# A change to a kernel

A Trainium2 kernel in Tile. Each change is traced through the code before it is run; then its result is given, and at the end why.

## The inputs

From the reference program:

~~~python
D_MODEL = 1024
BATCH = 1
SEQ = 512
DEPTH = 2
GRID_W = 64
CTX_LEN = 256
MIX_WIDTH = D_MODEL
F_GROUPS = 4
F_CH = MIX_WIDTH // 2 // F_GROUPS
F_WIDTH = F_GROUPS * F_CH
H_DIFF = 4
DH = MIX_WIDTH // 2 // H_DIFF // 2
DV = 2 * DH
QK_WIDTH = H_DIFF * 2 * DH
ATT_WIDTH = H_DIFF * DV
F0 = 0
Q0 = F0 + F_WIDTH
K0 = Q0 + QK_WIDTH
V0 = K0 + QK_WIDTH
G0 = V0 + ATT_WIDTH
EVEN_IN = G0 + MIX_WIDTH
CONV_WIDTH = MIX_WIDTH
CONV_K = 3
ODD_IN = 4 * CONV_WIDTH
N_EVEN = (DEPTH + 1) // 2
N_ODD = DEPTH // 2
ROPE_BASE = 10000.0
Q_BLOCK = 128
EPS = 1e-6
ATTN_SCALE = DH ** -0.5
HEAD_DIM = 64
A_HEADS = 8
A_KV = 2
B_HEADS = 8
B_KV = 2
C_HEADS = 16
D_FF = 2816
WINDOW = 128
NA_KH = 8
NA_KW = 16
ROPE_THETA = 10000.0
EVEN_IN_2 = (A_HEADS + 2 * A_KV + B_HEADS + 2 * B_KV) * HEAD_DIM
EVEN_OUT = (A_HEADS + B_HEADS) * HEAD_DIM
ODD_IN_2 = 3 * C_HEADS * HEAD_DIM
ODD_OUT = C_HEADS * HEAD_DIM
NEG_INF = -1e30
_drawn_inputs = setup_inputs
def setup_inputs(seed=0):
    out = dict(first_inputs(seed))
    for name, value in second_inputs(seed + 1).items():
        if name != "x":
            out[name + "_2"] = value
    return out
def setup_inputs(seed=0):
    import zlib
    import numpy as np
    out = dict(_drawn_inputs(seed))
    spreads = {}
    factors = {'even_q_norm': 8.0,
     'even_k_norm': 8.0,
     'even_lambda_q1': 8.0,
     'even_subln': 6.927,
     'mix_norm_2': 2.692,
     'a_q_norm_2': 8.0,
     'a_k_norm_2': 8.0,
     'b_sink_2': 64.0,
     'c_rel_bias_2': 7.107}
    for name, (base, spread) in spreads.items():
        noise = np.random.default_rng([zlib.crc32(name.encode()), seed]).standard_normal(out[name].shape)
        drawn = base * np.exp(spread * noise) if base else spread * noise
        out[name] = __import__('jax').numpy.asarray(drawn.astype(out[name].dtype))
    for name, factor in factors.items():
        out[name] = (out[name] * factor).astype(out[name].dtype)
    return out
~~~

## The kernel

This version passes the check below. Parts that the changes do not touch are left out, as marked.

~~~python
import math
from contextlib import ExitStack
from itertools import chain
import numpy as np
import concourse.bass as bass
import concourse.tile as tile
from concourse import mybir
F32 = mybir.dt.float32
F32R = mybir.dt.float32r
I32 = mybir.dt.int32
AF = mybir.ActivationFunctionType
ALU = mybir.AluOpType
# ... lines 13 to 16 left out
S = 512
SC = 256
GRID_W = 64
def f32(ap):
    return ap.bitcast(F32)
class Kernel:
# ... lines 23 to 28 left out
        self.filler = iter(())
        self.xs = []
    def pool(self, es, name, bufs=1, **k):
        if "space" not in k:
            k["reuse_waits"] = "tile"
        return es.enter_context(self.tc.tile_pool(name=name, bufs=bufs, **k))
    def P2(self, name="p2"):
        return self.pp.tile([128, 1024], F32, tag="p", name=name, bufs=2)
    def PQ(self, name):
        return self.pq.tile([128, 1024], F32, tag="q", name=name, bufs=1)
# ... lines 39 to 49 left out
        return self.pp.tile([128, S], F32, tag="s", name=name, bufs=1)
    def PX(self, name):
        self.turn ^= 1
        return self.pp.tile([128, S], F32, tag="gs"[self.turn], name=name, bufs=1)
    def chunk(self, src, n=1024, eng=None):
        nc = self.nc
        eng = eng or nc.vector
        raw = self.wp.tile([128, 1024], F32, tag="raw", name="raw", bufs=3)
        nc.sync.dma_start(raw[:, :n], src)
        h = self.wp.tile([128, 1024], F32R, tag="wh", name="wh", bufs=3)
        lo = self.wp.tile([128, 1024], F32R, tag="wl", name="wl", bufs=3)
        nc.scalar.copy(h[:, :n], raw[:, :n])
        eng.tensor_tensor(lo[:, :n], raw[:, :n], f32(h[:, :n]), ALU.subtract)
        return h, lo
    def mm3g(self, ps, ah, al, bh, bl, start, stop):
        t = self.nc.tensor
        t.matmul(ps, ah, bh, start=start, stop=False)
        yield
        t.matmul(ps, ah, bl, start=False, stop=False)
        yield
        t.matmul(ps, al, bh, start=False, stop=stop)
        yield
    def mm3(self, *a):
        for _ in self.mm3g(*a):
            pass
    def fill(self, n):
        for _ in range(n):
            next(self.filler, None)
    def drain(self):
        for _ in self.filler:
            pass
    def rsqrt(self, pool, out, v, scale, tag, act=False):
        nc = self.nc
        shape = [int(s) for s in out.shape]
# ... lines 84 to 107 left out
    def setup(self):
        nc, ctx = self.nc, self.ctx
        self.cp = self.pool(ctx, "const")
        self.pp = self.pool(ctx, "psum", bufs=4, space=PSUM)
        self.pq, self.n_pq, self.pq_stack = None, 0, ctx.enter_context(ExitStack())
        self.q_banks()
        self.wp = self.pool(ctx, "weights", bufs=3)
        self.npool = self.pool(ctx, "norm")
        cp = self.cp
        self.cols = cp.tile([128, 161], F32, name="cols")
        nc.sync.dma_start(self.cols, self.d["cols"])
        self.ones = cp.tile([128, 128], F32, name="ones")
# ... lines 120 to 122 left out
        self.ident = self.load_const(cp, "ident", (128, 128))
        self.adc = cp.tile([128, 96], F32, name="adc")
        self.lam = cp.tile([128, 1], F32, name="lam")
    def X(self, m):
        return self.xs[m // 4][:, m % 4]
    def x_half(self, i):
# ... lines 129 to 131 left out
        self.xs.append(t)
    def col(self, i):
        return self.cols[:, i:i + 1]
    def norm_tiles(self):
        xh = self.npool.tile([128, 8, S], F32R, tag="xh", name="xh")
        xl = self.npool.tile([128, 8, S], F32R, tag="xl", name="xl")
        return xh, xl
    def sumsq(self, acc, src, m, eng=None):
        nc = self.nc
        if m == 0:
            nc.scalar.activation(acc, src, AF.Square)
        else:
            sq = self.npool.tile([128, S], F32, tag="sq", name="sq", bufs=2)
            w = int(src.shape[-1])
            nc.scalar.activation(sq[:, :w], src, AF.Square)
            (eng or nc.gpsimd).tensor_tensor(acc, acc, sq[:, :w], ALU.add)
    def norm_in(self, g0):
        nc = self.nc
        xh, xl = self.norm_tiles()
        acc = self.npool.tile([128, S], F32, tag="acc", name="acc")
        def one(m):
            g = self.col(g0 + m)
            x = self.X(m)
            nc.scalar.activation(xh[:, m], x, AF.Identity, scale=g)
# ... lines 156 to 169 stand in the diff
        return r
    def norm_cols(self, pool, acc, n, scale, tag, act=False, ps=None):
        nc = self.nc
        ps = ps or self.P1("ps_c")
# ... lines 174 to 188 stand in the diff
    def norm_R(self, acc, n=S, scale=1.0 / 1024.0, r=None):
        if r is None:
            r = self.norm_cols(self.npool, acc, n, scale, "rn")
        return self.norm_bcast(self.norm_diag(r, n), n)
    def ffn(self, f, xh, xl, acc, nxt, permute=False):
        nc = self.nc
        gu, dn = self.d["ffn_gu"], self.d["ffn_dn"]
        with ExitStack() as es:
            ap = self.pool(es, f"act{f}")
            ah = ap.tile([128, 22, S], F32R, name="ah")
            al = ap.tile([128, 22, S], F32R, name="al")
            for j in range(22):
                ps = self.P3("gu")
                for part in range(2):
                    wh, wl = self.chunk(gu[f, j, part])
                    for k in range(8):
                        s = slice(k * 128, k * 128 + 128)
                        self.mm3(ps[:, part * S:part * S + S], wh[:, s], wl[:, s], xh[:, k], xl[:, k], k == 0, k == 7)
                if j == 0:
                    Rb = self.norm_R(acc)[:, None, :].to_broadcast([128, 2, S])
# ... lines 209 to 212 left out
                nc.scalar.copy(ah[:, j], gs[:, 1])
                nc.vector.tensor_tensor(al[:, j], gs[:, 1], f32(ah[:, j]), ALU.subtract)
            for m in range(8):
                ps = self.PX("dn")
                for c, n in ((0, 8), (8, 8), (16, 6)):
                    wh, wl = self.chunk(dn[f, m][:, c * 128:(c + n) * 128], n * 128)
# ... lines 219 to 221 left out
                if permute:
                    xn = ap.tile([128, 8, 8, 8], F32, tag="perm", name="perm")
# ... lines 224 to 231 left out
    def _layer0(self):
# ... lines 233 to 236 left out
        ch = cc.tile([128, 8, SC], F32R, name="ch")
        cl = cc.tile([128, 8, SC], F32R, name="cl")
        xh, xl = self.norm_tiles()
# ... lines 240 to 249 left out
        with ExitStack() as es:
# ... lines 251 to 256 left out
            def project_u():
                raw = []
# ... lines 259 to 261 left out
            def project_q():
                raw = []
                yield from self.l0_project(2, raw, xh, xl)
                st["q"] = self.l0_evac(re, raw, "qr")
            def project_v():
                raw = []
# ... lines 268 to 279 left out
            self.drain()
            qr = st["q"]
            self.filler = project_v()
            uh, ul = st["u"]
            dh, dl = qs("dh"), qs("dl")
            wh, wl = self.l0_dft_tables(dh, dl)
            for g in range(4):
                self.fill(2)
# ... lines 288 to 290 left out
                self.fill(14)
                self.l0_dft_channels(wh, wl, ab, fo[:, g])
                if g == 0:
                    self.ada_out(0)
                    self.ada_acc(ra, 1)
            q1, q2 = [None, None], [None, None]
            for half in range(2):
                q1[half], q2[half] = qs("q1"), qs("q2")
            for i in range(4):
                hl = self.l0_post(re, qr[:, i], rs[:, i], tabs, i, True)
                if i == 1:
                    self.ada_out(1)
                    self.ada_acc(ra, 2)
                for half in range(2):
                    maps = range(4 * half, 4 * half + 4)
# ... lines 306 to 312 stand in the diff
        with ExitStack() as es:
            rf = self.pool(es, "l0attn")
            yh, yl, head = self.l0_attention(rf, q1, q2, ks, st["v"], xh, xl, fo, qs, gate_w)
        self.x_half(1)
        right_b.close()
        acc = self.l0_out(yh, yl, head)
        right.close()
        return acc
    def l0_start(self, rc, xh, xl, ch, cl, raw):
        nc, d = self.nc, self.d
        sc = self.cp.tile([128, 8, 2], F32, name="silu_c")
        nc.scalar.activation(sc, self.cols[:, 64:80].rearrange("p (k v) -> p k v", v=2), AF.Silu)
# ... lines 325 to 330 left out
        def load(i):
            w = rc.tile([128, 8, S], F32, tag="adw", name="adw", bufs=3)
            for k in range(0, 8, 2):
                nc.sync.dma_start(w[:, k:k + 2], d["ada0"][i, :, k:k + 2])
            ada.append(w)
        def params(i):
            pr = self.pp.tile([128, S], F32, tag="g", name="ada", bufs=1)
            for k in range(8):
                nc.tensor.matmul(pr[0:2], sc[:, k], ada[i][:, k], start=k == 0, stop=k == 7)
                if k == 7:
                    rows = rc.tile([2, S], F32, tag="rows", name="rows", bufs=2)
                    nc.scalar.copy(rows, pr[0:2])
                    ada[i] = rows
                yield
        def columns(i):
            rows = ada[i]
            pt = self.P1("adat")
            for j in range(4):
                nc.tensor.transpose(pt[:, 2 * j:2 * j + 2], rows[:, j * 128:j * 128 + 128], self.ident[0:2, 0:2])
            for m in (2 * i, 2 * i + 1):
                o = m % 2 * 4
                nc.vector.tensor_tensor(mod[:, m], pt[:, o:o + 4].rearrange("p (s v) -> p s v", v=2),
                                        self.cols[:, 16 + m:32 + m:8, None].to_broadcast([128, 2, 2]), ALU.add)
                nc.vector.tensor_scalar(G[:, m], mod[:, m, 1], 1.0, self.col(m), ALU.add, ALU.mult)
        def modulation(i):
# ... lines 356 to 415 stand in the diff
        ps = self.pp.tile([128, S], F32, tag=tag, name="adar", bufs=1)
        for j in range(4):
            nc.tensor.matmul(ps[:, j:j + 1], self.ada_sums[:, j * 128:j * 128 + 128], self.one_col, start=True, stop=True)
        g = slice(group * 4, group * 4 + 4)
        nc.vector.tensor_tensor(self.adc[:, g], ps[:, 0:4], self.cols[:, 32 + group * 4:36 + group * 4], ALU.add)
# ... lines 421 to 436 stand in the diff
                for n, (ah, al, i) in enumerate(toks):
                    t = slice(i * 128, i * 128 + 128)
                    yield from self.mm3g(ps[n // 2][:, (n % 2) * 512:(n % 2) * 512 + 512], ah[:, kk, t], al[:, kk, t],
                                         wh[:, s], wl[:, s], kk == 0, kk == 7)
    def l0_evac(self, pool, raw, name):
        out = pool.tile([128, 2 * len(raw), S], F32, tag="l0raw", name=name)
        for i, ps in enumerate(raw):
            self.evac(out[:, 2 * i:2 * i + 2], ps[:, :].rearrange("p (a c) -> p a c", a=2))
        return out
    def l0_evac_split(self, raw, h, lo):
        nc = self.nc
        for i, ps in enumerate(raw):
            v = ps[:, :].rearrange("p (a c) -> p a c", a=2)
            t = slice(2 * i, 2 * i + 2)
            nc.scalar.copy(h[:, t], v)
            nc.vector.tensor_tensor(lo[:, t], v, f32(h[:, t]), ALU.subtract)
    def rope_tables(self, pool, g0):
# ... lines 454 to 458 left out
        tabs = [self.npool.tile([128, 2, 4, 64], F32, tag="R", name="tabq"),
                self.npool.tile([128, 2, 4, 64], F32, tag="sq", name="tabk", bufs=2)]
# ... lines 461 to 466 left out
    def head_rs(self, pool, raw, nt, nh):
        nc = self.nc
        ss = pool.tile([128, 6, 8], F32, tag="ss", name="ss")
        step = 3 if nt == 6 else 2
        for i in range(0, nt, step):
            sq = pool.tile([128, 1536], F32, tag="hl", name="sqh", bufs=2)
# ... lines 473 to 478 left out
    def rope(self, pool, xs, cos, sin, eng=None):
# ... lines 480 to 483 left out
        for n, (x, c, s) in enumerate(zip(xs, cos, sin)):
            shape = [int(v) for v in x.shape]
# ... lines 486 to 503 left out
    def token_split(self, pool, y, nh, both, bufs=2):
# ... lines 505 to 530 left out
    def l0_dft_tables(self, dh, dl):
        nc, d = self.nc, self.d
        for i in range(2):
            raw = self.wp.tile([128, 1024], F32, tag="raw", name="raw", bufs=3)
# ... lines 535 to 541 left out
        ps = self.PX("dft1")
# ... lines 543 to 546 left out
        A = ps[:, :].rearrange("p (a n) -> p a n", a=2)
# ... lines 548 to 565 left out
    def l0_attention(self, rf, q1, q2, ks, v, xh, xl, fo, qs, gate_w):
        nc, d = self.nc, self.d
        NK = SC + S
        st, head = {}, []
        yh, yl = [None, None], [None, None]
# ... lines 571 to 589 left out
        def combine(u):
# ... lines 591 to 595 left out
            nc.vector.scalar_tensor_tensor(p0, p0, sm[:, 2:3], p1, ALU.mult, ALU.subtract)
        def transposed(u):
            p = st.pop(("p", u, 0))
            if u % 2 == 0:
                st["a", u // 2] = rf.tile([128, 6, 256], F32, tag="at", name="at", bufs=2)
            at = st["a", u // 2]
            pt = self.PQ("at")
            for kt in range(6):
                nc.tensor.transpose(pt[:, kt * 128:kt * 128 + 128], p[:, kt * 128:kt * 128 + 128], self.ident)
            nc.scalar.copy(at[:, :, u % 2 * 128:u % 2 * 128 + 128], pt[:, 0:NK].rearrange("p (k q) -> p k q", k=6))
        def values(pair):
            h, qp = divmod(pair, 2)
            at = st.pop(("a", pair))
            po = self.P1("av")
            for kt in range(6):
                nc.tensor.matmul(po[:, 0:256], v[:, kt, h * 128:h * 128 + 128], at[:, kt], start=kt == 0, stop=kt == 5)
                if kt % 2:
                    yield
            o = rf.tile([128, 256], F32, tag="o", name="o", bufs=2)
            nc.scalar.copy(o, po[:, 0:256])
            sq = rf.tile([128, 256], F32, tag="osq", name="osq")
            nc.scalar.activation(sq, po[:, 0:256], AF.Square)
# ... lines 618 to 624 stand in the diff
            R = self.norm_bcast(st.pop(("dg", pair)), 256)
            yy = y[:, h, qp * 256:qp * 256 + 256]
            nc.vector.scalar_tensor_tensor(o, o, self.sub4, R[:, :256], ALU.mult, ALU.mult)
            nc.vector.tensor_tensor(yy, yy, o, ALU.mult)
        def split(half, m, src):
# ... lines 630 to 636 stand in the diff
                ps = self.pp.tile([128, S], F32, tag="g", name="gate", bufs=1)
                wh, wl = w
                if n < 7:
                    w = self.chunk(d["w_g0"][order[n + 1]], eng=nc.gpsimd)
                for k in range(8):
                    s = slice(k * 128, k * 128 + 128)
                    yield from self.mm3g(ps, wh[:, s], wl[:, s], xh[:, k], xl[:, k], k == 0, k == 7)
                sg = self.npool.tile([128, S], F32, tag="sq", name="sg", bufs=2) if m < 4 else y[:, m - 4]
                with self.tc.high_priority():
                    nc.scalar.activation(sg, ps, AF.Tanh, scale=0.5)
                    nc.vector.scalar_tensor_tensor(sg, sg, 1.0, ps, ALU.add, ALU.mult)
                if m < 4:
# ... lines 649 to 668 stand in the diff
                for m in range(2):
                    split(1, m, y[:, m])
                self.filler = out()
                self.fill(9)
            if s < 16 and not even and 0 <= pair - 1:
                subln(pair - 1)
            if s >= 16 and even:
                subln(pair - 1)
            if s == 16:
                split(1, 2, y[:, 2])
            if s in (1, 6, 11):
                self.ada_out(2 + s // 5)
            if s in (2, 7, 12):
                self.ada_acc(rf, 3 + s // 5)
            if s == 17:
                self.ada_out(5)
            av = values(pair) if even and 0 <= pair < 8 else iter(())
# ... lines 686 to 689 left out
            self.fill(fills[0])
            next(av, None)
            if not even and 0 <= pair < 8:
                subln_rows(pair)
            if 0 <= s - 2 < 16:
                transposed(s - 2)
            self.fill(fills[1])
            next(av, None)
            if s < 16:
                scores(s, 1)
            next(av, None)
            self.fill(fills[2])
            next(av, None)
        self.drain()
        split(1, 3, y[:, 3])
        return yh, yl, head
# ... lines 706 to 749 stand in the diff
                    for part in range(2):
                        wh, wl = self.chunk(d["w_in1"][j, 2 * pair + part])
                        for k in range(8):
                            s = slice(k * 128, k * 128 + 128)
                            self.mm3(p[:, part * S:part * S + S], wh[:, s], wl[:, s], xh[:, k], xl[:, k], k == 0, k == 7)
                    ps.append(p)
                u = us[j % 2]
                cg = lp.tile([128, S], F32, tag="cg", name="cg", bufs=2)
                nc.scalar.copy(cg, ps[0][:, 0:S])
                nc.vector.tensor_tensor(u[:, 1:S + 1], cg, ps[0][:, S:2 * S], ALU.mult)
                w = [self.col(81 + 3 * j + t) for t in range(3)]
                cv = lp.tile([128, S], F32, tag="cvs", name="cvs", bufs=2)
                nc.vector.tensor_scalar(cv, u[:, 0:S], w[0], None, ALU.mult)
                nc.vector.scalar_tensor_tensor(cv, u[:, 1:S + 1], w[1], cv, ALU.mult, ALU.add)
                nc.vector.scalar_tensor_tensor(cv, u[:, 2:S + 2], w[2], cv, ALU.mult, ALU.add)
                sg = lp.tile([128, S], F32, tag="sgc", name="sgc", bufs=2)
# ... lines 766 to 768 left out
                nc.scalar.copy(yh[:, j], cv)
                nc.vector.tensor_tensor(yl[:, j], cv, f32(yh[:, j]), ALU.subtract)
            nxt = self.norm_in(105)
            self.w_out(d["w_out1"], lambda k: (yh[:, k], yl[:, k]), lambda m: self.adc[:, 24 + m:25 + m], nxt[3])
        return nxt
    def w_out(self, w, y, gate, one):
        nc = self.nc
        for m in range(8):
            ps = self.P3("wo")
            wh, wl = self.chunk(w[m])
# ... lines 779 to 784 left out
    def even(self, xh, xl, acc):
        with self.tc.manual_schedule(engines={mybir.EngineType.PE}):
            return self._even(xh, xl, acc)
    def _even(self, xh, xl, acc):
        nc, d = self.nc, self.d
        es = ExitStack()
# ... lines 791 to 793 left out
        rb = self.npool.tile([128, 2, 4, 64], F32, tag="sq", name="rope1", bufs=2)
# ... lines 795 to 810 left out
            out = ep.tile([128, S], F32, tag="raw", name="rawh", bufs=2)
# ... lines 812 to 815 left out
        def head_norm(v, nh):
            sq = ep.tile([128, 2, 4, 64], F32, tag="t1", name="sqh", bufs=2)
# ... lines 818 to 823 left out
        def post(kind, hf, tp, ps):
            tt = slice(2 * tp, 2 * tp + 2)
            cols = slice(tp * 256, tp * 256 + 256)
# ... lines 827 to 834 left out
            raw = scaled(ps, r[1] if kind == "qb" else r[0], tp)
# ... lines 836 to 881 left out
        for n in range(10):
# ... lines 883 to 886 left out
            self.drain()
        mask = self.npool.tile([128, S], F32, tag="acc", name="mask")
        nc.sync.dma_start(mask[:, 0:384], d["win_mask"])
        self.filler = chain(*(unit(n, *units[n]) for n in (10, 11)))
        qq = [qs[i] for i in (("qa", 0), ("qa", 1), ("qb", 0), ("qb", 1))]
        nxt = self.even_attention(ep, qq, kk, vv, mask, sink, turns[8:10], slot)
# ... lines 893 to 895 left out
    def even_attention(self, ep, qs, kk, vv, mask, sink, turns, slot):
        nc, d = self.nc, self.d
        st = {}
# ... lines 899 to 907 left out
        def scores(u):
# ... lines 909 to 912 left out
            for i in range(2):
                n = 2 * qp + i
                lo, hi = span(u, i)
# ... lines 916 to 920 left out
            with self.tc.high_priority():
                if u < 16:
                    nc.vector.tensor_reduce(sm[:, 0:2], ps[:, :].rearrange("p (a k) -> p a k", a=2), AX.X, ALU.max, negate=True)
                    src = [ps[:, 0:S], ps[:, S:2 * S]]
                else:
                    for i in range(2):
                        n = 2 * qp + i
                        lo, hi = span(u, i)
# ... lines 929 to 934 left out
                    src = [p[:, 0, 0:(span(u, 0)[1] - span(u, 0)[0]) * 128], p[:, 1, 0:(span(u, 1)[1] - span(u, 1)[0]) * 128]]
# ... lines 936 to 948 left out
        def turn(u):
# ... lines 950 to 952 left out
            todo = [(i, (kb - span(u, i)[0]) * 128) for kb, qq in blocks(u) for i in qq]
            for n in range(0, len(todo), 4):
# ... lines 955 to 958 left out
                src, dst = slice(0, len(part) * 128), slice(n * 128, (n + len(part)) * 128)
# ... lines 960 to 962 left out
        def values(u):
# ... lines 964 to 978 left out
            e, pair = hd % 2, hd // 2
            if hd % 4 == 0:
                outs.append(slot("o"))
            oo = outs[pair // 2][:, pair % 2]
            if e == 0:
                st["of"] = self.npool.tile([128, S], F32, tag="dg", name="o")
            o = st["of"]
            lo = ep.tile([64, S], F32, tag="raw", name="avlo", bufs=2)
            nc.scalar.copy(lo, po[64:128])
            nc.vector.tensor_tensor(o[64 * e:64 * e + 64], po[0:64], lo, ALU.add)
            if e == 1:
                nc.scalar.copy(oo[:, 0], o)
                nc.vector.tensor_tensor(oo[:, 1], o, f32(oo[:, 0]), ALU.subtract)
        def out_half(half, m, ps):
            wh, wl = self.chunk(d["w_out2"][m, :, half * S:half * S + S], S, nc.vector if half else nc.gpsimd)
            for k in range(4):
                s = slice(k * 128, k * 128 + 128)
                oo = outs[2 * half + k // 2][:, k % 2]
                yield from self.mm3g(ps, wh[:, s], wl[:, s], oo[:, 0], oo[:, 1], k == 0, k == 3)
# ... lines 998 to 1004 stand in the diff
            fills = 11 if s < 3 else 1 + s % 2 if s < 31 else 3
            if s == 3:
                self.drain()
            tr = turn(s - 3) if 0 <= s - 3 < 32 else iter(())
            next(tr, None)
            self.fill(fills)
            if s < 32:
                scores(s)
            self.fill(fills)
            next(tr, None)
            if s in (1, 3):
                turns[s // 2]()
            self.fill(fills)
            if 0 <= s - 5 < 32:
                values(s - 5)
        self.drain()
        self.q_banks()
        nxt = self.norm_in(113)
        for m in range(8):
            ps = self.P3("wo")
            for _ in out_half(1, m, ps[:, 0:S]):
                pass
            nxt[3](m)
        return nxt
# ... lines 1029 to 1033 left out
    def _odd(self, xh, xl, acc):
        nc, d = self.nc, self.d
        es = ExitStack()
# ... lines 1037 to 1041 left out
        def load(n):
            if n < len(units):
                kind, j, part = units[n]
                if kind == "qk":
                    weights[n] = [self.chunk(d["w_qk3"][j, part])]
                elif part == 0:
                    weights[n] = weights[n + 1] = [self.chunk(d["w_v3"][j, c]) for c in range(2)]
        def unit(n):
# ... lines 1050 to 1057 left out
            else:
                steps = chain(*(self.mm3g(ps[:, i * 256:i * 256 + 256], xh[:, k, t], xl[:, k, t],
                                          w[k // 4][0][:, c], w[k // 4][1][:, c], k == 0, k == 7)
                                for i in range(2) for k in range(8)
                                for t in (slice((2 * part + i) * 128, (2 * part + i) * 128 + 128),)
                                for c in (slice(k % 4 * 256, k % 4 * 256 + 256),)))
                for _ in steps:
                    next(steps)
                    yield
            post = queries_keys if kind == "qk" else values_of
            if "R" in norm:
                post(j, part, ps)
            else:
                ready.append((post, j, part, ps))
        def queries_keys(j, part, ps):
            src = op.tile([128, S], F32, tag="qkn", name="qkn")
            t = op.tile([128, 2, S], F32R, tag="qk"[part], name="qk"[part], bufs=2)
            if part == 0:
                nc.vector.scalar_tensor_tensor(src[:, ::-1], ps, 0.125, norm["R"], ALU.mult, ALU.mult)
            else:
                nc.vector.tensor_tensor(src, ps, norm["R"], ALU.mult)
            for e in range(2):
                a, b = slice(64 * e, 64 * e + 64), slice(64 - 64 * e, 128 - 64 * e)
                nc.scalar.copy(t[a, e], src[a])
                nc.vector.tensor_tensor(t[b, e], src[a], f32(t[a, e]), ALU.subtract)
# ... lines 1083 to 1090 stand in the diff
                vs[j] = op.tile([128, 7, 4, 128], F32R, tag="v", name="v", bufs=2)
            v = vs[j]
            for i in range(2):
                src = ps[:, i * 256:i * 256 + 256].rearrange("p (h e) -> p h e", e=64)
                t = 2 * part + i
                rr = norm["r"][:, t:t + 1]
                nc.scalar.activation(v[:, t, :, 0:64], src, AF.Copy, scale=rr)
                nc.vector.scalar_tensor_tensor(v[:, t, :, 64:128], src, rr, f32(v[:, t, :, 0:64]), ALU.mult, ALU.subtract)
            if part == 1:
                nc.sync.dma_start(f32(v[0:64, 4:7]), f32(v[64:128, 0:3]))
                nc.sync.dma_start(f32(v[64:128, 4:7]), f32(v[0:64, 1:4]))
        st, outs = {}, []
        def bias(hd):
            bt = op.tile([128, 3, 256], F32, tag="bt", name="bt")
            b = d["rel_bias"]
            for g in range(3):
                for half in range(2):
                    off = 32 - 8 * g + 8 * half
                    src = bass.AP(tensor=b.tensor, offset=b[hd, off:off + 1].offset, ap=[[32, 8], [1, 8], [1, 256]])
                    nc.sync.dma_start(bt[64 * half:64 * half + 64, g], src)
            bm = op.tile([128, 4, 256], F32, tag="bm", name="bm")
            for t in range(4):
                nc.gpsimd.tensor_tensor(bm[:, t].rearrange("p (b a c) -> p b a c", b=4, a=8),
                                        bt[:, (t + 1) // 2].rearrange("p (a b c) -> p b a c", b=4, a=8),
                                        mask[:, t, :, None, :].to_broadcast([128, 4, 8, 8]), ALU.add)
# ... lines 1116 to 1137 left out
        def turn(hd):
# ... lines 1139 to 1141 left out
            for h in range(2):
# ... lines 1143 to 1146 left out
                src, n = pt[:, :].rearrange("p (k q) -> p k q", k=4), slice(4 * h, 4 * h + 4)
# ... lines 1148 to 1150 left out
        def values(hd):
# ... lines 1152 to 1157 left out
            if e == 0:
                outs.append(op.tile([128, 2, S], F32R, name=f"oo{j}"))
# ... lines 1160 to 1163 left out
            lo = self.npool.tile([64, 4, 128], F32, tag="sq", name="avlo", bufs=2)
# ... lines 1165 to 1171 left out
        def out_half(half, m, ps):
            wh, wl = self.chunk(d["w_out3"][m, :, half * S:half * S + S], S)
            for k in range(4):
                s = slice(k * 128, k * 128 + 128)
                oo = outs[4 * half + k]
                yield from self.mm3g(ps, wh[:, s], wl[:, s], oo[:, 0], oo[:, 1], k == 0, k == 3)
            nc.vector.tensor_tensor(self.X(m), ps, self.X(m), ALU.add)
# ... lines 1179 to 1184 left out
        self.filler = chain(*(unit(n) for n in range(len(units))),
                            *(out_half(0, m, self.PX("wo")) for m in range(8)))
# ... lines 1187 to 1189 left out
        dg = self.norm_diag(norm["r"], S)
        self.fill(20)
        norm["R"] = self.norm_bcast(dg, ps=self.PT("ps_r"))
        for post, *a in ready:
            post(*a)
        self.fill(52)
        for s in range(17):
            tr = turn(s - 1) if s else iter(())
            n = 9 if s < 13 else 6
            if s < 16:
                scores(s)
                if s < 15:
                    bias(s + 1)
            self.fill(n)
            next(tr, None)
            self.fill(n)
            next(tr, None)
            self.fill(2 * n)
            if s:
                values(s - 1)
        self.drain()
        self.q_banks()
        nxt = self.norm_in(129)
        for m in range(8):
            ps = self.P3("wo")
            for _ in out_half(1, m, ps[:, 0:S]):
                pass
# ... lines 1217 to 1234 stand in the diff
            for m in range(8):
                nc.sync.dma_start(self.out[:, m], self.X(m))
        cols = self.layer0()
        if upto == 1:
            return dump()
        xh, xl, acc, _ = self.layer1(cols)
        if upto == 2:
            return dump()
        for f in range(4):
            if f % 2 == 0:
                nxt = self.norm_in(137 + 4 * f) if upto > 3 + f // 2 * 3 else None
# ... lines 1246 to 1258 stand in the diff
            xh, xl, acc, _ = nxt
            if f == 0:
                xh, xl, acc, _ = self.even(xh, xl, acc)
                if upto == 4:
                    return dump()
            elif f == 2:
                xh, xl, acc, _ = self.odd(xh, xl, acc)
                if upto == 7:
                    return dump()
        self.final(acc)
def _constants():
    t = np.arange(S)
    out = {"ident": np.eye(128)}
# ... lines 1272 to 1297 left out
        st = np.clip(cq - 8, 0, GRID_W - 16)[:, None, None]
# ... lines 1299 to 1364 left out
def build(nc, arrays, upto=99):
# ... lines 1366 to 1378 left out
~~~

## The check

Each version is built for the chip and then run in the instruction-level simulator with its race detector on. The run must end, and the outputs must be finite and agree with the reference within bounds. A version can fail by a data race, a semaphore race, a deadlock, NaN or inf, wrong values, a read of memory that it has not written, or a refusal by the build. The simulator fills memory that was never written with NaN and refuses most reads of bytes that still belong to an earlier tile. Tile gives a tile its slot at its first write; tiles of one tag take their slots in the order in which the code first writes them, while other ready work may be reordered; a deadlock over slots is found when the kernel is built. The race detector takes semaphore waits and drains, with what follows from them, as order. Queue order serves between TensorE's matmuls and transposes, except in the row-tile case below; on another engine it does not order a compute instruction's write after an earlier compute instruction's read, whatever the distance. It also counts as data races, when nothing orders them, two engines on one PSUM bank and 32-partition quadrant, reads included; two matmuls from different row tiles of one tiling mode into one bank and quadrant; and two Pool instructions in which different Q7 cores both read or both write the same 16 partitions, the cores being counted from each operand's start partition. A wait on an engine's compute instruction covers its earlier compute instructions. Most reads of SBUF or PSUM bytes last written under another tensor's name are refused, padding included.

## Change 1, to the kernel above

~~~diff
--- before.py
+++ after.py
@@ -156,14 +156,18 @@
             nc.vector.scalar_tensor_tensor(xl[:, m], x, g, f32(xh[:, m]), ALU.mult, ALU.subtract)
             self.sumsq(acc, x, m)
         return xh, xl, acc, one
-    def cols_add(self, ps, src, m):
-        nc = self.nc
-        n = int(src.shape[-1])
+    def cols_add(self, ps, src, n):
+        nc = self.nc
         sq = self.npool.tile([128, S], F32, tag="sq", name="sq", bufs=2)
-        nc.scalar.activation(sq[:, :n], src, AF.Square)
-        for i in range(n // 128):
-            nc.tensor.matmul(ps[:, i:i + 1], sq[:, i * 128:i * 128 + 128], self.one_col,
-                             start=m + i == 0, stop=m == 7 and i == n // 128 - 1)
+        if n == 0:
+            self.sq_acc = self.npool.tile([128, S], F32, tag="acc", name="acc")
+        nc.scalar.activation(self.sq_acc if n == 0 else sq, src, AF.Square)
+        if 0 < n < 6:
+            nc.gpsimd.tensor_tensor(self.sq_acc, self.sq_acc, sq, ALU.add)
+        for t in ([self.sq_acc] if n == 5 else []) + ([sq] if n > 5 else []):
+            for i in range(4):
+                nc.tensor.matmul(ps[:, i:i + 1], t[:, i * 128:i * 128 + 128], self.one_col,
+                                 start=n + i == 5, stop=n == 7 and i == 3)
     def cols_rsqrt(self, pool, ps, n, scale, tag, act=False):
         r = pool.tile([128, n // 128], F32, tag=tag, name="rcol")
         self.rsqrt(pool, r, ps[:, 0:n // 128], scale, tag, act)
@@ -174,15 +178,22 @@
         for i in range(n // 128):
             nc.tensor.matmul(ps[:, i:i + 1], acc[:, i * 128:i * 128 + 128], self.one_col, start=True, stop=True)
         return self.cols_rsqrt(pool, ps, n, scale, tag, act)
-    def norm_diag(self, r, n, tag="dg", pool=None):
-        dg = (pool or self.npool).tile([128, n], F32, tag=tag, name="dg")
-        for i in range(n // 128):
-            self.nc.vector.tensor_scalar(dg[:, i * 128:i * 128 + 128], self.ident, r[:, i:i + 1], None, ALU.mult)
+    def norm_diag(self, r, n, tag="dg", pool=None, pieces=False):
+        if pieces:
+            dg = [pool.tile([128, 128], F32, name=f"dg{i}") for i in range(n // 128)]
+        else:
+            dg = (pool or self.npool).tile([128, n], F32, tag=tag, name="dg")
+            dg = [dg[:, i:i + 128] for i in range(0, n, 128)]
+        for i, t in enumerate(dg):
+            self.nc.vector.tensor_scalar(t, self.ident, r[:, i:i + 1], None, ALU.mult)
         return dg
-    def norm_bcast(self, dg, n=S, tag="R", pool=None, ps=None):
+    def norm_bcast(self, dg, n=S, tag="R", pool=None, ps=None, direct=False):
         nc = self.nc
         ps = ps or self.P1("ps_r")
-        nc.tensor.matmul(ps[:, :n], self.ones, dg[:, :n], start=True, stop=True)
+        for i in range(0, n, 128):
+            nc.tensor.matmul(ps[:, i:i + 128], self.ones, dg[i // 128], start=True, stop=True)
+        if direct:
+            return ps
         R = (pool or self.npool).tile([128, n], F32, tag=tag, name="R")
         nc.scalar.copy(R, ps[:, :n])
         return R
@@ -306,7 +317,7 @@
                     for q, off in ((q1, 0), (q2, 64)):
                         self.fill(5)
                         self.transposes(hl, off, q[half], slice(i * 128, i * 128 + 128), maps)
-            gate_w = self.chunk(self.d["w_g0"][4], eng=nc.gpsimd)
+            gate_w = self.chunk(self.d["w_g0"][0], eng=nc.gpsimd)
             self.drain()
         left.close()
         self.x_half(0)
@@ -356,60 +367,65 @@
             for m in (2 * i, 2 * i + 1):
                 for src, R, hh, ll, v in ((x0, Rs[0], xh, xl, 0), (c0, Rs[1], ch, cl, 1)):
                     self.modulate(src[:, m], R, hh[:, m], ll[:, m], G[:, m, v:v + 1], mod[:, m, 0, v:v + 1])
-        load(0)
-        load(1)
         for m in range(0, 8, 2):
             nc.sync.dma_start(x0[:, m:m + 2], d["xT"][:, m:m + 2])
         nc.sync.dma_start(c0, d["ctxT"])
+        load(0)
+        pre = [self.chunk(d["w_in0"][0, 0])]
+        load(1)
         load(2)
+        pre.append(self.chunk(d["w_in0"][0, 1]))
         load(3)
+        dg = []
         self.filler = chain(*(params(i) for i in range(4)))
-        self.fill(10)
-        columns(0)
-        self.fill(6)
-        dg = []
         for src, n in ((x0, S), (c0, SC)):
             acc = rc.tile([128, n], F32, name=f"acc{n}")
             for m in range(8):
                 self.sumsq(acc, src[:, m], m, nc.vector)
+            self.fill(3)
             dg.append(self.norm_diag(self.norm_cols(rc, acc, n, 1.0 / 1024.0, f"rn{n}", True), n, f"dg{n}", rc))
-        columns(1)
+        self.fill(2)
         Rs = [self.norm_bcast(dg[0], S, "R", rc), self.norm_bcast(dg[1], SC, "R2", rc)]
+        columns(0)
         self.fill(8)
-        params3 = self.filler
-        key = self.l0_project(0, raw, xh, xl, ch, cl)
+        pars = self.filler
+        key = self.l0_project(0, raw, xh, xl, ch, cl, pre)
         for i in range(4):
             modulation(i)
             self.filler = key
             self.fill(18)
-            if i in (0, 2):
-                columns(2 + i // 2)
+            if i < 3:
+                columns(i + 1)
             self.fill(18)
-            if i == 1:
-                self.filler = params3
-                self.drain()
+            if i < 2:
+                self.filler = pars
+                self.fill(8)
         self.filler = key
         self.drain()
-    def modulate(self, x, R, h, lo, g, sh, t=None):
+    def modulate(self, x, R, h, lo, g, sh, t=None, eng=None):
         nc = self.nc
         t = x if t is None else t
         nc.vector.scalar_tensor_tensor(t, x, g, R, ALU.mult, ALU.mult)
         nc.scalar.activation(h, t, AF.Identity, bias=sh)
-        nc.vector.scalar_tensor_tensor(lo, t, sh, f32(h), ALU.add, ALU.subtract)
-    def ada_acc(self, pool, group, bufs=2):
+        (eng or nc.vector).scalar_tensor_tensor(lo, t, sh, f32(h), ALU.add, ALU.subtract)
+    def ada_acc(self, pool, group, bufs=2, eng=None):
         nc, d = self.nc, self.d
         acc = self.npool.tile([128, S], F32, tag="acc", name="adacc")
-        now = self.tc.cur_priority
-        self.tc.cur_priority = now + 200
+        eng = eng or nc.vector
         for k in range(8):
-            w = pool.tile([128, S], F32, tag="araw", name="araw", bufs=bufs)
-            nc.sync.dma_start(w, d["ada1"][group, k])
+            if pool is None:
+                if k % 2 == 0:
+                    two = self.wp.tile([128, 1024], F32, tag="raw", name="raw", bufs=3)
+                    nc.sync.dma_start(two[:, :].rearrange("p (a c) -> p a c", a=2), d["ada1"][group, k:k + 2].rearrange("a p c -> p a c"))
+                w = two[:, k % 2 * S:k % 2 * S + S]
+            else:
+                w = pool.tile([128, S], F32, tag="araw", name="araw", bufs=bufs)
+                nc.sync.dma_start(w, d["ada1"][group, k])
             s = self.silu_c[:, k, 0:1]
             if k == 0:
-                nc.vector.tensor_scalar(acc, w, s, None, ALU.mult)
+                eng.tensor_scalar(acc, w, s, None, ALU.mult)
             else:
-                nc.vector.scalar_tensor_tensor(acc, w, s, acc, ALU.mult, ALU.add)
-        self.tc.cur_priority = now
+                eng.scalar_tensor_tensor(acc, w, s, acc, ALU.mult, ALU.add)
         self.ada_sums = acc
     def ada_out(self, group, tag="s"):
         nc = self.nc
@@ -421,16 +437,16 @@
         if group in (4, 5):
             n = group * 4 - 16
             nc.vector.scalar_tensor_tensor(self.adc[:, g], self.adc[:, g], 1.0, self.cols[:, 8 + n:12 + n], ALU.add, ALU.mult)
-    def l0_project(self, grp, ps, xh, xl, ch=None, cl=None):
+    def l0_project(self, grp, ps, xh, xl, ch=None, cl=None, pre=()):
         toks = [(xh, xl, i) for i in range(4)]
         if ch is not None:
             toks = [(ch, cl, i) for i in range(2)] + toks
         ps += [self.P3("proj") for _ in range(len(toks) // 2)]
-        w = self.chunk(self.d["w_in0"][grp, 0])
+        w = list(pre)
         for c in range(4):
-            wh, wl = w
-            if c < 3:
-                w = self.chunk(self.d["w_in0"][grp, c + 1])
+            while len(w) < min(c + 2, 4):
+                w.append(self.chunk(self.d["w_in0"][grp, len(w)]))
+            wh, wl = w[c]
             for k in range(2):
                 kk = 2 * c + k
                 s = slice(k * 512, k * 512 + 512)
@@ -618,7 +634,7 @@
             st["o", pair] = o, sq
         def subln_rows(pair):
             o, sq = st["o", pair]
-            st["dg", pair] = self.norm_diag(self.norm_cols(rf, sq, 256, 1.0 / 128.0, "rl"), 256)
+            st["dg", pair] = self.norm_diag(self.norm_cols(rf, sq, 256, 1.0 / 128.0, "rl", pair > 5), 256)
         def subln(pair):
             h, qp = divmod(pair, 2)
             o, sq = st.pop(("o", pair))
@@ -630,7 +646,7 @@
             nc.scalar.copy(yh[half][:, m], src)
             nc.vector.tensor_tensor(yl[half][:, m], src, f32(yh[half][:, m]), ALU.subtract)
         def gates():
-            order = (4, 0, 5, 1, 6, 2, 7, 3)
+            order = (0, 4, 1, 5, 2, 6, 3, 7)
             yh[0], yl[0] = qs("yh"), qs("yl")
             w = gate_w
             for n, m in enumerate(order):
@@ -649,20 +665,24 @@
                     nc.vector.tensor_tensor(fo[:, m], fo[:, m], sg, ALU.mult)
                     split(0, m, fo[:, m])
         def out():
-            for m in range(3):
-                if m % 2 == 0:
+            for n in range(8):
+                m = n // 2 + (0 if n % 2 else 4)
+                if n in (0, 4):
                     pair = self.P2("wo")
-                head.append((pair[:, m % 2 * S:m % 2 * S + S], *self.chunk(d["w_out0"][m])))
-            for k in (0, 1, 2, 4, 5, 3, 6):
-                s = slice(k * 128, k * 128 + 128)
-                for pm, wh, wl in head:
-                    yield from self.mm3g(pm, wh[:, s], wl[:, s], yh[k // 4][:, k % 4], yl[k // 4][:, k % 4], k == 0, False)
-            head.append((pair[:, S:2 * S],))
+                ps = pair[:, n // 2 % 2 * S:n // 2 % 2 * S + S] if m > 3 else self.pp.tile([128, S], F32, tag="g", name="wo", bufs=1)
+                wh, wl = self.chunk(d["w_out0"][m, :, 0:S], S)
+                for k in range(4):
+                    s = slice(k * 128, k * 128 + 128)
+                    yield from self.mm3g(ps, wh[:, s], wl[:, s], yh[0][:, k], yl[0][:, k], k == 0, k == 3 and m < 4)
+                if m > 3:
+                    head.append(ps)
+                else:
+                    nc.vector.scalar_tensor_tensor(self.X(m), ps, self.adc[:, m:m + 1], self.X(m), ALU.mult, ALU.add)
         self.filler = gates()
         for s in range(21):
             even = s % 2 == 0
             pair = s // 2 - 2
-            fills = ((0, 4, 4) if even else (5, 6, 5)) if s < 16 else (4, 4, 5)
+            fills = ((0, 0, 8) if even else (8, 8, 0)) if s < 16 else (6, 6, 5)
             if s == 16:
                 self.drain()
                 yh[1], yl[1] = qs("yh"), qs("yl")
@@ -706,44 +726,60 @@
     def l0_out(self, yh, yl, head):
         nc, d = self.nc, self.d
         cols = self.P1("ps_c")
-        if True:
-            for m in range(10):
-                if m < 8:
-                    if m in (4, 6):
-                        pair = self.PQ("wo") if m == 4 else self.P2("wo")
-                    if m < 3:
-                        ps, wh, wl = head[m]
-                    else:
-                        ps = head[3][0] if m == 3 else pair[:, m % 2 * S:m % 2 * S + S]
-                        wh, wl = self.chunk(d["w_out0"][m])
-                    for k in range(7 if m < 3 else 0, 8):
-                        s = slice(k * 128, k * 128 + 128)
-                        self.mm3(ps, wh[:, s], wl[:, s], yh[k // 4][:, k % 4], yl[k // 4][:, k % 4], k == 0, k == 7)
-                    x = self.X(m)
-                    nc.vector.scalar_tensor_tensor(x, ps, self.adc[:, m:m + 1], x, ALU.mult, ALU.add)
-                if m > 1:
-                    self.cols_add(cols, self.X(m - 2), m - 2)
+        order = (4, 5, 6, 7, 0, 1, 2, 3)
+        def mms(n):
+            if n < 4:
+                ps = head[n]
+            elif n == 4:
+                ps = self.pp.tile([128, S], F32, tag="g", name="wo", bufs=1)
+            else:
+                ps = (self.PQ("wo") if n == 5 else self.P2("wo"))[:, 0:S]
+            wh, wl = self.chunk(d["w_out0"][order[n], :, S:2 * S], S)
+            for k in range(4):
+                s = slice(k * 128, k * 128 + 128)
+                self.mm3(ps, wh[:, s], wl[:, s], yh[1][:, k], yl[1][:, k], k == 0 and n > 3, k == 3)
+            return ps
+        def add(n, ps):
+            x, m = self.X(order[n]), order[n]
+            nc.vector.scalar_tensor_tensor(x, ps, self.adc[:, m:m + 1], x, ALU.mult, ALU.add)
+        todo = []
+        for n in range(8):
+            todo.append((n, mms(n)))
+            if n > 3 or n % 2:
+                for a in todo:
+                    add(*a)
+                todo = []
+            if n == 3:
+                self.cols_add(cols, self.X(order[0]), 0)
+                self.cols_add(cols, self.X(order[1]), 1)
+            elif n > 3:
+                self.cols_add(cols, self.X(order[n - 2]), n - 2)
+        for n in (6, 7):
+            self.cols_add(cols, self.X(order[n]), n)
         return cols
     def layer1(self, cols):
         nc, d = self.nc, self.d
-        R = self.norm_R(None, r=self.cols_rsqrt(self.npool, cols, S, 1.0 / 1024.0, "rn", True))
+        r = self.cols_rsqrt(self.npool, cols, S, 1.0 / 1024.0, "rn", True)
         xh, xl = self.norm_tiles()
         with ExitStack() as es:
             lp = self.pool(es, "conv")
+            R = self.norm_bcast(self.norm_diag(r, S, pool=lp, pieces=True), direct=True)
             yh = lp.tile([128, 8, S], F32R, name="yh")
             yl = lp.tile([128, 8, S], F32R, name="yl")
             for m in range(8):
-                xn = lp.tile([128, S], F32, tag="xn", name="xn", bufs=2)
-                self.modulate(self.X(m), R, xh[:, m], xl[:, m], self.adc[:, 16 + m:17 + m], self.adc[:, 8 + m:9 + m], xn)
-            for g in (6, 7):
-                self.ada_acc(lp, g, 4)
-                self.ada_out(g)
+                xn = lp.tile([128, S], F32, tag="xn", name="xn", bufs=4)
+                self.modulate(self.X(m), R, xh[:, m], xl[:, m], self.adc[:, 16 + m:17 + m], self.adc[:, 8 + m:9 + m], xn,
+                              nc.gpsimd if m % 2 else None)
             us = []
             for i in range(2):
                 u = lp.tile([128, S + 2], F32, name=f"u{i}")
-                nc.vector.memset(u, 0.0)
+                nc.gpsimd.memset(u, 0.0)
                 us.append(u)
             for j in range(8):
+                if j in (2, 4):
+                    self.ada_acc(None, 5 + j // 2, eng=nc.gpsimd)
+                if j in (3, 5):
+                    self.ada_out(5 + j // 2)
                 ps = []
                 for pair in range(2):
                     p = self.P3("cv")
@@ -998,7 +1034,8 @@
             nc.vector.tensor_tensor(self.X(m), ps, self.X(m), ALU.add)
         def first_half():
             for m in range(8):
-                yield from out_half(0, m, self.pp.tile([128, S], F32, tag="g", name="wo", bufs=1))
+                one = m % 2 or s < 31
+                yield from out_half(0, m, self.pp.tile([128, S], F32, tag="g", name="wo", bufs=1) if one else self.P2("wo")[:, 0:S])
         for s in range(37):
             if s == 20:
                 self.filler = first_half()
@@ -1083,8 +1120,10 @@
             qk[j, part] = t
             if part == 1:
                 x = op.tile([128, 2, S], F32R, tag="k2", name="k2", bufs=2)
-                nc.sync.dma_start(f32(x[0:64]), f32(t[64:128]))
-                nc.sync.dma_start(f32(x[64:128]), f32(t[0:64]))
+                for e in range(2):
+                    a, b = slice(64 * e, 64 * e + 64), slice(64 - 64 * e, 128 - 64 * e)
+                    nc.scalar.copy(x[b, e], src[a])
+                    nc.gpsimd.tensor_tensor(x[a, e], src[a], f32(t[a, e]), ALU.subtract)
                 qk[j, 2] = x
         def values_of(j, part, ps):
             if part == 0:
@@ -1217,18 +1256,34 @@
             nxt[3](m)
         es.close()
         return nxt
-    def final(self, acc):
-        nc = self.nc
-        R = self.norm_R(acc)
-        for m in range(8):
-            y = self.npool.tile([128, S], F32, tag="sq", name="fin", bufs=2)
-            nc.vector.scalar_tensor_tensor(y, self.X(m), self.col(153 + m), R, ALU.mult, ALU.mult)
-            nc.sync.dma_start(self.out[:, m], y)
+    def final_step(self, cols, m):
+        nc = self.nc
+        x = self.X(m)
+        self.cols_add(cols, x, m)
+        if m == 5:
+            nc.scalar.activation(self.warm, self.sq_acc[:, 0:1], AF.Sqrt)
+        nc.scalar.activation(x, x, AF.Identity, scale=self.col(153 + m))
+    def final(self, cols):
+        nc = self.nc
+        with ExitStack() as es:
+            fp = self.pool(es, "final")
+            r = self.cols_rsqrt(fp, cols, S, 1.0 / 1024.0, "rn", True)
+            ps = self.norm_bcast(self.norm_diag(r, S, pool=fp, pieces=True), direct=True)
+            R = fp.tile([128, S], F32, name="Rf")
+            nc.scalar.copy(R, ps)
+            for n, m in enumerate((0, 1, 2, 3, 4, 5, 6, 7)):
+                y = fp.tile([128, S], F32, name=f"y{m}")
+                if n % 3 == 2:
+                    nc.gpsimd.tensor_tensor(y, self.X(m), R, ALU.mult)
+                else:
+                    nc.vector.tensor_tensor(y, self.X(m), ps, ALU.mult)
+                (nc.scalar if n % 2 else nc.sync).dma_start(self.out[:, m], y)
     def run(self, upto=99):
         nc = self.nc
         self.setup()
         self.one_col = self.cp.tile([128, 1], F32, name="one_col")
         nc.vector.memset(self.one_col, 1.0)
+        self.warm = self.cp.tile([128, 1], F32, name="warm")
         self.sub4 = self.cp.tile([128, 1], F32, name="sub4")
         nc.vector.tensor_scalar(self.sub4, self.col(80), 0.5 * (1.0 - (0.8 - 0.6 * math.exp(-0.3 * 0))), None, ALU.mult)
         def dump():
@@ -1246,13 +1301,9 @@
             elif f == 1:
                 nxt = self.norm_in(121)
             else:
-                nxt = (None, None, self.npool.tile([128, S], F32, tag="acc", name="acc"), None)
-            last = f == 3
-            if last:
-                a3 = nxt[2]
-                step = lambda m: self.sumsq(a3, self.X(m), m)
-            else:
-                step = nxt[3] if nxt else (lambda m: None)
+                c3 = self.P2("ps_c")
+                nxt = (None, None, c3, lambda m: self.final_step(c3, m))
+            step = nxt[3] if nxt and upto != (3, 5, 6, 8)[f] else (lambda m: None)
             self.ffn(f, xh, xl, acc, step, permute=f == 1)
             if upto == (3, 5, 6, 8)[f]:
                 return dump()
~~~

### Trace

1. Hunks in order.
 - `cols_add`: squares for n<6 summed in `sq_acc` (npool tag "acc"), matmuls only for n=5,6,7.
 - `norm_diag`/`norm_bcast`: lists of 128-column pieces; `direct` returns the PSUM tile.
 - `gate_w`: chunk 0 instead of 4.
 - `l0_start`: load order, `pre` chunks, fill counts.
 - `modulate`, `ada_acc`: engine argument; `ada_acc(None)` uses wp "raw".
 - `l0_project`: consumes `pre`.
 - `subln_rows`: `act` for pair>5.
 - `gates`, `out`, fills: new orders; tags "p", "g".
 - `l0_out`: second halves; tags "p", "q", "g", "s".
 - `layer1`: R in PSUM, GpSimd work, ada groups 6 and 7 inside the j loop.
 - `first_half`: some outputs in tag "p".
 - `queries_keys`: two DMAs become ScalarE copies and `nc.gpsimd.tensor_tensor` on 64 partitions.
 - `final_step`, `final`, `run`: norm sums in a "p" tile, `warm`, new pool.

2. `cols_add` accumulation. Does column 1 add onto stale data? At n=5, i=0 `start=n + i == 5` is true; at i=1 it is false. The Trainium skill's PSUM page says `first_mm` clears the bits of the whole bank in the written quadrants, so columns 1–3 overwrite at n=5 and add at n=6 and 7. `sq_acc` holds squares 0–5, written by ScalarE at n=0 and added by GpSimd at n=1..5, before the matmul. The eight squares each count once.

3. `l0_start` fills. Each `params(i)` yields 8 times. Before `columns(0)` the count is 3+3+2=8, so the copy to `rows` at k=7 has been emitted. `fill(8)` completes params 1; i=0 runs params 2 after `columns(1)`; i=1 runs params 3 after `columns(2)`; i=2 calls `columns(3)`. `modulation(i)` always follows `columns(i)`. The projection consumes 18 steps per kk, so 36 cover kk=2i and 2i+1, the columns just modulated.
 `load(3)` takes the first of three "adw" slots, freed by params 0, whose inputs were issued earlier on the same queue. `pre` holds two of three weight slots; c=1 takes the third, c=2 reuses the one read at c=0. No cycle.

4. `gates`: is y gated before `subln` multiplies it? One m takes 24 steps. Gate m=4 is n=1, evacuated on the 49th step; `subln(0)` runs at s=7 after 4×8+3×16=80. m=5 needs 97 and has 128 at s=11; m=6 needs 145 and has 176 at s=15; m=7 is drained at s=16. `gate_w` 0 matches `order[0]`.

5. `out` and `l0_out`. n=0,2,4,6 give m=4,5,6,7 into four separate banks of two "p" tiles; `head[n]` matches `order[n]`. These groups stay open with stop false and continue with start false. n=1,3,5,7 finish m=0..3 in "g" and add to X(0..3), loaded by `x_half(0)`; `l0_out` adds their second halves. X(4..7) are touched after `x_half(1)`. n=6's `P2` follows the adds that release the first pair. `cols` has its first write at `cols_add`'s n=5, after earlier "s" work. No wait points backwards.

6. `layer1`. `scalar_tensor_tensor(t, x, g, R...)` has only R in PSUM, one tensor input, allowed by the PSUM page. GpSimd's `lo` reads t, sh and h, all SBUF, from partition 0. `ada_out(6)` at j=3 writes adc 24:28 and `ada_out(7)` at j=5 writes 28:32, before `w_out` reads 24+m. The four paired "raw" tiles of each group are read by GpSimd and released in order. The pool drops its "araw" slots (8 KiB) and gains two "xn" slots (4 KiB) plus 2 KiB of pieces.

7. `first_half` at s≥31: can the extra "p" tile block `scores(31)`? One slot comes from scores 29, the other from scores 30; each is released by softmax readers, not by the out half. It closes.

8. `final`. c3 first writes at m=5, when the "gu" tiles are finished. `nc.scalar.copy(R, ps)` and VectorE's multiplies read one bank; Tile serialises two engines in one bank of a tensor. X is scaled in place after its Square, tracked on the same tile. `warm` reads `sq_acc` after its last add. Output is x·g·R, as before.

9. `queries_keys` values. For e=0, a=0:64, b=64:128: `x[b, e]` gets src[a], equal to t[a,e]; `x[a, e]` gets src[a] − t[a,e], equal to t[b,e]. e=1 mirrors it, so every byte of x matches the removed DMAs.

10. The same lines on the Pool queue. At e=1 all operands start at partition 64:
 `nc.gpsimd.tensor_tensor(x[a, e], src[a], f32(t[a, e]), ALU.subtract)`.
 Counted from the operand's start, core 0 serves 64–79 and core 3 serves 112–127. At e=0 cores 0–3 serve 0–63, no overlap with e=1. What else runs on Pool? `bias(s + 1)` issues four 128-partition `nc.gpsimd.tensor_tensor` into `bm`, in which core 4 reads and writes 64–79. Different cores thus both read and both write the same 16 partitions, a pair that the check counts, reads included.

11. Does anything order the pair? In trip s the code writes `scores(s)`, `bias(s + 1)`, then `self.fill(n)`, whose units call `queries_keys`. The e=1 subtract waits for src (VectorE from PSUM and `norm["R"]`) and t (ScalarE); neither chain contains the new `bm`. Its consumer is `scores(s + 1)`, later in the code. The `bm` and `x`/`src` tiles share no bytes, so no data dependency asks for a wait. The GPSIMD page of the Trainium skill says consecutive Pool instructions are no barrier between the cores: a core starts N+1 when its own share of N is done. The removed DMAs had no such core mapping. The e=0 instruction in between adds no wait on `bias`.
 In the other direction, a later `bias` waits for its DMA and for readers of the old `bm`; that covers e=1 if those readers already used this k2. Some waits in the left-out lines could cover a pair, but the printed lines show none.

12. Weighing. The orders, fills, slots and values of steps 2–9 close. The exposed place is the Pool subtract at partition 64 beside full-width Pool work, with no printed wait between them. The expected first failure is a reported data race there; the doubt is whether hidden waits happen to order each pair.

Verdict before the run: it fails with a data race (chance of passing: 39 in 100).

### Result

The version was refused by the build.

~~~text
ValueError: I-3080: Engine Pool is invalid for TensorScalarPtr instruction. Must be DVE. A scalar_tensor_tensor runs only on the Vector engine (DVE), and the compiler refuses the program. Use nc.vector.scalar_tensor_tensor
  line 1420, in build: Kernel(ctx, tc, d, out).run(upto)
  line 1295, in run: xh, xl, acc, _ = self.layer1(cols)
  line 771, in layer1: self.modulate(self.X(m), R, xh[:, m], xl[:, m], self.adc[:, 16 + m:17 + m], self.adc[:, 8 + m:9 + m], xn,
  line 410, in modulate: (eng or nc.vector).scalar_tensor_tensor(lo, t, sh, f32(h), ALU.add, ALU.subtract)
~~~

## Trying a fix

The build refuses a `scalar_tensor_tensor` on Pool: message I-3080 calls the instruction TensorScalarPtr and admits only DVE. Its innermost frame is the `lo` line of `modulate`, reached from `layer1`. There the change passes `nc.gpsimd if m % 2 else None`: m = 0 falls back to `nc.vector`, and m = 1 is the first call on Pool. Step 6 checked the operands' memories, not the opcode. The same slip stands later in `layer1`: `ada_acc(None, 5 + j // 2, eng=nc.gpsimd)` gives Pool one `tensor_scalar` with a pointer scalar and seven `scalar_tensor_tensor` per group. A repair can send both to VectorE. Mending the two calls in `layer1` suffices, since the helpers already default to `nc.vector`; the deferred ada groups, paired loads and PSUM-resident `R` stay.

~~~diff
--- before.py
+++ after.py
@@ -769,6 +769,5 @@
             for m in range(8):
                 xn = lp.tile([128, S], F32, tag="xn", name="xn", bufs=4)
-                self.modulate(self.X(m), R, xh[:, m], xl[:, m], self.adc[:, 16 + m:17 + m], self.adc[:, 8 + m:9 + m], xn,
-                              nc.gpsimd if m % 2 else None)
+                self.modulate(self.X(m), R, xh[:, m], xl[:, m], self.adc[:, 16 + m:17 + m], self.adc[:, 8 + m:9 + m], xn)
             us = []
             for i in range(2):
@@ -778,5 +777,5 @@
             for j in range(8):
                 if j in (2, 4):
-                    self.ada_acc(None, 5 + j // 2, eng=nc.gpsimd)
+                    self.ada_acc(None, 5 + j // 2)
                 if j in (3, 5):
                     self.ada_out(5 + j // 2)
~~~

Both helpers fall back to `nc.vector`, so no printed Pool `scalar_tensor_tensor` remains, and no tile or byte is added. The values are unchanged. VectorE's reads release the paired "raw" tiles in code order, so no slot cycle is expected. The larger risk is the fault that the refusal hid: the Pool subtract at partition 64 in `queries_keys`, beside `bias`, with no printed wait between them, as steps 10 and 11 describe. That makes a race report more likely than a pass. Chance of passing: 27 in 100.

The patched version passed the check.

The run confirms that taking both uses off Pool cures the fault for the check; the patched version was not run on a chip. It gives up the Pool offload of the odd `lo` tiles and of ada groups 6 and 7. By the message's rule the seven `scalar_tensor_tensor` of each `ada_acc` group would be refused on Pool too; no run shows that alone, since both calls were mended together. The forecast's "the fault that the refusal hid" did not appear: no race was reported.

## Why change 1 failed

The rule that decides the case comes from the build's message: Pool may not run a `scalar_tensor_tensor`, wherever its operands lie. Before the change `modulate` and `ada_acc` issued these instructions on `nc.vector` by name, and that protected them; the new engine argument took the protection away.

On a chip. The build refuses this version, so no program exists and nothing reaches a chip.

The trace in hindsight. Step 6 went wrong. It says "GpSimd's `lo` reads t, sh and h, all SBUF, from partition 0" and so checks memories and partitions, but not whether Pool may run the instruction. The `ada_acc` form with `eng=nc.gpsimd` got only a word about tile release. The printed code held a hint: every such call printed before the change is on `nc.vector`, while the Pool arithmetic printed there is `tensor_tensor`.

Steps 10 to 12 spent the forecast on a Pool race at partition 64, from the lack of a printed wait. The patched version keeps `nc.gpsimd.tensor_tensor(x[a, e], src[a], f32(t[a, e]), ALU.subtract)` and passed with no race reported. Step 11 granted that left-out lines could hold a wait, yet the verdict took no printed wait as probably no order. Step 12 is also false where it names the Pool subtract as the exposed place and a data race as the first failure: the build refused the `lo` line of `modulate` first. That pass does not settle the pair on a chip. The fill counts of steps 3 and 4 recount correctly.

To carry over. When a change moves an existing call to another engine, check first that this engine runs that instruction at all; here `scalar_tensor_tensor` is accepted only on the Vector engine, while the plain `tensor_tensor` built on Pool.
